# Start of the kernel reworked: a dedicated first projection chunk with finer loads and pinned ACT/DVE order, a smaller constant table, split vector load, and a later row-scale broadcast

A Trainium2 kernel in Tile, reviewed for correctness before it was run.

## The reference

~~~python
import math
import jax, jax.numpy as jnp
from jax import lax
import numpy as np
D_MODEL = 2048
BATCH = 1
SEQ = 256
DEPTH = 1
PLE_DIM = 256
D_MIX = D_MODEL
MLSTM_HEADS = 4
MLSTM_HEAD_DIM = (D_MIX // 2) // MLSTM_HEADS
MLSTM_WIDTH = MLSTM_HEADS * MLSTM_HEAD_DIM
MLSTM_CHUNK = 64
FOX_HEADS = 8
FOX_HEAD_DIM = (D_MIX - MLSTM_WIDTH) // FOX_HEADS
FOX_WIDTH = FOX_HEADS * FOX_HEAD_DIM
FOX_BLOCK = 128
D_FF = ((8 * D_MODEL // 3 + 255) // 256) * 256
CONV_WIDTH = 3
EPS = 1e-6
IN_SIZES = (MLSTM_WIDTH, MLSTM_WIDTH, MLSTM_WIDTH, MLSTM_WIDTH, MLSTM_HEADS, MLSTM_HEADS,
            FOX_WIDTH, FOX_WIDTH, FOX_WIDTH, FOX_HEADS)
IN_TOTAL = sum(IN_SIZES)
def rms_norm(x, g):
    xf = x.astype(jnp.float32)
    y = xf * lax.rsqrt(jnp.mean(xf * xf, axis=-1, keepdims=True) + EPS)
    return (y * g.astype(jnp.float32)).astype(x.dtype)
def mlstm_chunkwise(q, k, v, ig, lf):
    B, H, S, d = q.shape
    L = MLSTM_CHUNK
    nc = S // L
    k = k * (d ** -0.5)
    def to_chunks(t):
        return jnp.moveaxis(t.reshape((B, H, nc, L) + t.shape[3:]), 2, 0)
    qc, kc, vc = to_chunks(q), to_chunks(k), to_chunks(v)
    igc = to_chunks(ig)
    bc = jnp.cumsum(to_chunks(lf), axis=-1)
    causal = jnp.tril(jnp.ones((L, L), dtype=bool))
    def step(carry, inp):
        C, n, m = carry
        qi, ki, vi, ii, bi = inp
        inter = bi + m[..., None]
        D = jnp.where(causal, bi[..., :, None] - bi[..., None, :] + ii[..., None, :], -jnp.inf)
        m_comb = jnp.maximum(inter, jnp.max(D, axis=-1))
        w_intra = jnp.exp(D - m_comb[..., None])
        w_inter = jnp.exp(inter - m_comb)
        s = jnp.einsum('bhtd,bhsd->bhts', qi, ki) * w_intra
        num = jnp.einsum('bhts,bhsv->bhtv', s, vi) + w_inter[..., None] * jnp.einsum('bhtk,bhkv->bhtv', qi, C)
        den = jnp.sum(s, axis=-1) + w_inter * jnp.einsum('bhtk,bhk->bht', qi, n)
        h = num / jnp.maximum(jnp.abs(den), jnp.exp(-m_comb))[..., None]
        bL = bi[..., -1]
        g = bL[..., None] - bi + ii
        m_new = jnp.maximum(bL + m, jnp.max(g, axis=-1))
        wk = jnp.exp(g - m_new[..., None])
        decay = jnp.exp(bL + m - m_new)
        C = decay[..., None, None] * C + jnp.einsum('bhsk,bhsv->bhkv', ki * wk[..., None], vi)
        n = decay[..., None] * n + jnp.einsum('bhs,bhsk->bhk', wk, ki)
        return (C, n, m_new), h
    init = (jnp.zeros((B, H, d, d), jnp.float32), jnp.zeros((B, H, d), jnp.float32),
            jnp.zeros((B, H), jnp.float32))
    _, hs = lax.scan(step, init, (qc, kc, vc, igc, bc))
    return jnp.moveaxis(hs, 0, 2).reshape(B, H, S, d)
def forgetting_attention(q, k, v, logf):
    B, S, H, d = q.shape
    nb = S // FOX_BLOCK
    F = jnp.cumsum(logf, axis=1).transpose(0, 2, 1)
    kt = k.transpose(0, 2, 1, 3)
    vt = v.transpose(0, 2, 1, 3)
    qb = q.reshape(B, nb, FOX_BLOCK, H, d).transpose(1, 0, 3, 2, 4)
    Fq = F.reshape(B, H, nb, FOX_BLOCK).transpose(2, 0, 1, 3)
    kpos = jnp.arange(S)
    scale = d ** -0.5
    def one_block(args):
        qi, Fqi, bi = args
        qpos = bi * FOX_BLOCK + jnp.arange(FOX_BLOCK)
        s = jnp.einsum('bhqd,bhkd->bhqk', qi, kt, preferred_element_type=jnp.float32) * scale
        s = s + Fqi[..., None] - F[:, :, None, :]
        s = jnp.where(kpos[None, :] <= qpos[:, None], s, -jnp.inf)
        pr = jax.nn.softmax(s, axis=-1)
        return jnp.einsum('bhqk,bhkd->bhqd', pr.astype(vt.dtype), vt)
    out = lax.map(one_block, (qb, Fq, jnp.arange(nb)))
    return out.transpose(1, 0, 3, 2, 4).reshape(B, S, H * d)
def causal_dwconv(a, w, b):
    y = lax.conv_general_dilated(a, w[:, None, :].astype(a.dtype), window_strides=(1,),
                                 padding=[(CONV_WIDTH - 1, 0)],
                                 dimension_numbers=('NWC', 'WIO', 'NWC'),
                                 feature_group_count=a.shape[-1])
    return y + b.astype(a.dtype)
def first_inputs(seed: int = 0) -> dict:
    key = jax.random.key(seed)
    ks = jax.random.split(key, 20)
    nrm = jax.random.normal
    f32 = jnp.float32
    x = nrm(ks[0], (BATCH, SEQ, D_MODEL), f32)
    p = nrm(ks[1], (DEPTH, BATCH, SEQ, PLE_DIM), f32)
    mix_norm_g = 1.0 + 0.02 * nrm(ks[2], (DEPTH, D_MODEL), f32)
    w_in = nrm(ks[3], (DEPTH, D_MODEL, IN_TOTAL), f32) * D_MODEL ** -0.5
    m_i_bias = 0.1 * nrm(ks[4], (DEPTH, MLSTM_HEADS), f32)
    m_f_bias = jnp.linspace(3.0, 6.0, MLSTM_HEADS, dtype=f32)[None, :] + 0.01 * nrm(ks[5], (DEPTH, MLSTM_HEADS), f32)
    mlstm_gate_bias = jnp.concatenate([m_i_bias, m_f_bias], axis=-1)
    mlstm_out_g = 1.0 + 0.02 * nrm(ks[6], (DEPTH, MLSTM_WIDTH), f32)
    fox_q_g = 1.0 + 0.02 * nrm(ks[7], (DEPTH, FOX_HEAD_DIM), f32)
    fox_k_g = 1.0 + 0.02 * nrm(ks[8], (DEPTH, FOX_HEAD_DIM), f32)
    fox_f_bias = jnp.linspace(1.0, 5.0, FOX_HEADS, dtype=f32)[None, :] + 0.01 * nrm(ks[9], (DEPTH, FOX_HEADS), f32)
    w_out = nrm(ks[10], (DEPTH, D_MIX, D_MODEL), f32) * D_MIX ** -0.5
    ffn_norm_g = 1.0 + 0.02 * nrm(ks[11], (DEPTH, D_MODEL), f32)
    w_up = nrm(ks[12], (DEPTH, D_MODEL, 2 * D_FF), f32) * D_MODEL ** -0.5
    conv_w = nrm(ks[13], (DEPTH, CONV_WIDTH, D_FF), f32) * CONV_WIDTH ** -0.5
    conv_b = 0.02 * nrm(ks[14], (DEPTH, D_FF), f32)
    w_down = nrm(ks[15], (DEPTH, D_FF, D_MODEL), f32) * D_FF ** -0.5
    ple_norm_g = 1.0 + 0.02 * nrm(ks[16], (DEPTH, D_MODEL), f32)
    w_ple_gate = nrm(ks[17], (DEPTH, D_MODEL, D_MODEL), f32) * D_MODEL ** -0.5
    w_ple_proj = nrm(ks[18], (DEPTH, PLE_DIM, D_MODEL), f32) * PLE_DIM ** -0.5
    return {"x": x, "p": p, "mix_norm_g": mix_norm_g, "w_in": w_in,
            "mlstm_gate_bias": mlstm_gate_bias, "mlstm_out_g": mlstm_out_g,
            "fox_q_g": fox_q_g, "fox_k_g": fox_k_g, "fox_f_bias": fox_f_bias,
            "w_out": w_out, "ffn_norm_g": ffn_norm_g, "w_up": w_up, "conv_w": conv_w,
            "conv_b": conv_b, "w_down": w_down, "ple_norm_g": ple_norm_g,
            "w_ple_gate": w_ple_gate, "w_ple_proj": w_ple_proj}
def first_block(x, p, mix_norm_g, w_in, mlstm_gate_bias, mlstm_out_g, fox_q_g, fox_k_g, fox_f_bias,
              w_out, ffn_norm_g, w_up, conv_w, conv_b, w_down, ple_norm_g, w_ple_gate, w_ple_proj):
    B, S, _ = x.shape
    f32 = jnp.float32
    split_points = np.cumsum(IN_SIZES)[:-1].tolist()
    for i in range(DEPTH):
        h = rms_norm(x, mix_norm_g[i])
        z = h @ w_in[i]
        mq, mk, mv, mo, mi, mf, fq, fk, fv, ff = jnp.split(z, split_points, axis=-1)
        def heads_a(t):
            return t.reshape(B, S, MLSTM_HEADS, MLSTM_HEAD_DIM).transpose(0, 2, 1, 3).astype(f32)
        ig = (mi + mlstm_gate_bias[i, :MLSTM_HEADS]).astype(f32).transpose(0, 2, 1)
        lf = jax.nn.log_sigmoid((mf + mlstm_gate_bias[i, MLSTM_HEADS:]).astype(f32)).transpose(0, 2, 1)
        ha = mlstm_chunkwise(heads_a(mq), heads_a(mk), heads_a(mv), ig, lf)
        ha = rms_norm(ha.transpose(0, 2, 1, 3), mlstm_out_g[i].reshape(MLSTM_HEADS, MLSTM_HEAD_DIM))
        ha = (ha.reshape(B, S, MLSTM_WIDTH) * jax.nn.sigmoid(mo.astype(f32))).astype(x.dtype)
        qb = rms_norm(fq.reshape(B, S, FOX_HEADS, FOX_HEAD_DIM), fox_q_g[i])
        kb = rms_norm(fk.reshape(B, S, FOX_HEADS, FOX_HEAD_DIM), fox_k_g[i])
        vb = fv.reshape(B, S, FOX_HEADS, FOX_HEAD_DIM)
        logf = jax.nn.log_sigmoid((ff + fox_f_bias[i]).astype(f32))
        hb = forgetting_attention(qb, kb, vb, logf).astype(x.dtype)
        x = x + jnp.concatenate([ha, hb], axis=-1) @ w_out[i]
        h = rms_norm(x, ffn_norm_g[i])
        u = h @ w_up[i]
        a, g = jnp.split(u, 2, axis=-1)
        a = causal_dwconv(a, conv_w[i], conv_b[i])
        x = x + (jax.nn.gelu(a, approximate=False) * g) @ w_down[i]
        gate = jax.nn.sigmoid(rms_norm(x, ple_norm_g[i]) @ w_ple_gate[i])
        x = x + gate * (p[i].astype(x.dtype) @ w_ple_proj[i])
    return x
D_MIX_2 = D_MODEL
CONV_W = D_MIX_2 // 2
CONV_GROUPS = 16
GLA_HEADS = 4
GLA_DV = D_MIX_2 - CONV_W
HEAD_V = GLA_DV // GLA_HEADS
GLA_DK = GLA_DV // 2
HEAD_K = GLA_DK // GLA_HEADS
GATE_RANK = 16
GATE_TAU = 16
CHUNK = 64
CONV_K = 3
D_FF_2 = 5632
D_IN = 3 * CONV_W + 2 * GLA_DK + 2 * GLA_DV + GATE_RANK
def rmsnorm(x, w):
    x32 = x.astype(jnp.float32)
    y = x32 * lax.rsqrt(jnp.mean(x32 * x32, axis=-1, keepdims=True) + EPS)
    return (y * w.astype(jnp.float32)).astype(x.dtype)
def causal_dwconv3(u, w):
    s = u.shape[1]
    up = jnp.pad(u, ((0, 0), (CONV_K - 1, 0), (0, 0)))
    return up[:, :s] * w[0] + up[:, 1:s + 1] * w[1] + up[:, 2:] * w[2]
def gla_chunked(q, k, v, log_a):
    bsz, s, h, dk = q.shape
    dv = v.shape[-1]
    nc = s // CHUNK
    def to_chunks(t):
        return t.reshape(bsz, nc, CHUNK, h, t.shape[-1]).transpose(1, 0, 3, 2, 4).astype(jnp.float32)
    mask = jnp.tril(jnp.ones((CHUNK, CHUNK), dtype=bool))[None, None, :, :, None]
    def step(state, inp):
        qc, kc, vc, gc = inp
        b = jnp.cumsum(gc, axis=2)
        diff = b[:, :, :, None, :] - b[:, :, None, :, :]
        decay = jnp.exp(jnp.where(mask, diff, -jnp.inf))
        scores = jnp.einsum('bhid,bhjd,bhijd->bhij', qc, kc, decay)
        o = jnp.einsum('bhij,bhje->bhie', scores, vc) + jnp.einsum('bhid,bhde->bhie', qc * jnp.exp(b), state)
        b_last = b[:, :, -1:, :]
        state = jnp.exp(b_last[:, :, 0, :])[..., None] * state + jnp.einsum(
            'bhjd,bhje->bhde', kc * jnp.exp(b_last - b), vc)
        return state, o
    state0 = jnp.zeros((bsz, h, dk, dv), jnp.float32)
    _, o = lax.scan(step, state0, (to_chunks(q), to_chunks(k), to_chunks(v), to_chunks(log_a)))
    return o.transpose(1, 0, 3, 2, 4).reshape(bsz, s, h, dv)
def hybrid_mixer(h, w_in, conv_w, gate_w2, gate_b, gla_norm_w, w_out):
    bsz, s, _ = h.shape
    proj = h @ w_in
    splits = np.cumsum([CONV_W, CONV_W, CONV_W, GLA_DK, GLA_DK, GLA_DV, GLA_DV])
    cb, cc, cx, q, k, v, r, a_lr = jnp.split(proj, splits, axis=-1)
    y_conv = cb * causal_dwconv3(cc * cx, conv_w)
    log_a = jax.nn.log_sigmoid((a_lr @ gate_w2 + gate_b).astype(jnp.float32)) / GATE_TAU
    q = q.reshape(bsz, s, GLA_HEADS, HEAD_K) * (HEAD_K ** -0.5)
    k = k.reshape(bsz, s, GLA_HEADS, HEAD_K)
    v = v.reshape(bsz, s, GLA_HEADS, HEAD_V)
    log_a = log_a.reshape(bsz, s, GLA_HEADS, HEAD_K)
    o = gla_chunked(q, k, v, log_a).astype(h.dtype)
    o = rmsnorm(o, gla_norm_w) * jax.nn.silu(r.reshape(bsz, s, GLA_HEADS, HEAD_V))
    y_gla = o.reshape(bsz, s, GLA_DV)
    return jnp.concatenate([y_conv, y_gla], axis=-1) @ w_out
def conv_ffn(h, w_up, ffn_conv_w, w_down):
    u = causal_dwconv3(h @ w_up, ffn_conv_w)
    g, val = jnp.split(u, 2, axis=-1)
    return (jax.nn.silu(g) * val) @ w_down
def second_inputs(seed: int = 0) -> dict:
    key = jax.random.key(seed)
    ks = jax.random.split(key, 20)
    n = jax.random.normal
    f = jnp.float32
    L = DEPTH
    return {
        "x": n(ks[0], (BATCH, SEQ, D_MODEL), f),
        "c": n(ks[1], (BATCH, D_MODEL), f),
        "w_mod": n(ks[2], (L, D_MODEL, 6 * D_MODEL), f) * (0.5 * D_MODEL ** -0.5),
        "b_mod": 0.01 * n(ks[3], (L, 6 * D_MODEL), f),
        "mix_pre_w": 1.0 + 0.05 * n(ks[4], (L, D_MODEL), f),
        "mix_post_w": 1.0 + 0.05 * n(ks[5], (L, D_MODEL), f),
        "w_in": n(ks[6], (L, D_MODEL, D_IN), f) * D_MODEL ** -0.5,
        "conv_w": n(ks[7], (L, CONV_K, CONV_W), f) * CONV_K ** -0.5,
        "gate_w2": n(ks[8], (L, GATE_RANK, GLA_DK), f) * GATE_RANK ** -0.5,
        "gate_b": 0.01 * n(ks[9], (L, GLA_DK), f),
        "gla_norm_w": 1.0 + 0.05 * n(ks[10], (L, HEAD_V), f),
        "w_out": n(ks[11], (L, D_MIX_2, D_MODEL), f) * D_MIX_2 ** -0.5,
        "ffn_pre_w": 1.0 + 0.05 * n(ks[12], (L, D_MODEL), f),
        "ffn_post_w": 1.0 + 0.05 * n(ks[13], (L, D_MODEL), f),
        "w_up": n(ks[14], (L, D_MODEL, 2 * D_FF_2), f) * D_MODEL ** -0.5,
        "ffn_conv_w": n(ks[15], (L, CONV_K, 2 * D_FF_2), f) * CONV_K ** -0.5,
        "w_down": n(ks[16], (L, D_FF_2, D_MODEL), f) * D_FF_2 ** -0.5,
    }
def second_block(x, c, w_mod, b_mod, mix_pre_w, mix_post_w, w_in, conv_w, gate_w2, gate_b, gla_norm_w,
              w_out, ffn_pre_w, ffn_post_w, w_up, ffn_conv_w, w_down):
    c_act = jax.nn.silu(c)
    for l in range(DEPTH):
        mod = (c_act @ w_mod[l] + b_mod[l])[:, None, :]
        sh_m, sc_m, g_m, sh_f, sc_f, g_f = jnp.split(mod, 6, axis=-1)
        h = rmsnorm(x, mix_pre_w[l]) * (1 + sc_m) + sh_m
        y = hybrid_mixer(h, w_in[l], conv_w[l], gate_w2[l], gate_b[l], gla_norm_w[l], w_out[l])
        x = x + g_m * rmsnorm(y, mix_post_w[l])
        h = rmsnorm(x, ffn_pre_w[l]) * (1 + sc_f) + sh_f
        y = conv_ffn(h, w_up[l], ffn_conv_w[l], w_down[l])
        x = x + g_f * rmsnorm(y, ffn_post_w[l])
    return x
def setup_inputs(seed=0):
    out = dict(first_inputs(seed))
    for name, value in second_inputs(seed + 1).items():
        if name != "x":
            out[name + "_2"] = value
    return out
def reference(
    x, p, mix_norm_g, w_in, mlstm_gate_bias, mlstm_out_g, fox_q_g, fox_k_g, fox_f_bias, w_out,
    ffn_norm_g, w_up, conv_w, conv_b, w_down, ple_norm_g, w_ple_gate, w_ple_proj, c_2, w_mod_2,
    b_mod_2, mix_pre_w_2, mix_post_w_2, w_in_2, conv_w_2, gate_w2_2, gate_b_2, gla_norm_w_2,
    w_out_2, ffn_pre_w_2, ffn_post_w_2, w_up_2, ffn_conv_w_2, w_down_2,
):
    x = first_block(
        x, p, mix_norm_g, w_in, mlstm_gate_bias, mlstm_out_g, fox_q_g, fox_k_g, fox_f_bias,
        w_out, ffn_norm_g, w_up, conv_w, conv_b, w_down, ple_norm_g, w_ple_gate, w_ple_proj,
    )
    return second_block(
        x, c_2, w_mod_2, b_mod_2, mix_pre_w_2, mix_post_w_2, w_in_2, conv_w_2, gate_w2_2,
        gate_b_2, gla_norm_w_2, w_out_2, ffn_pre_w_2, ffn_post_w_2, w_up_2, ffn_conv_w_2,
        w_down_2,
    )
_drawn_inputs = setup_inputs
def setup_inputs(seed=0):
    import zlib
    import numpy as np
    out = dict(_drawn_inputs(seed))
    spreads = {}
    factors = {'mlstm_out_g': 7.127,
     'fox_q_g': 8.0,
     'fox_k_g': 8.0,
     'ffn_norm_g': 3.949,
     'conv_b': 5.588,
     'ple_norm_g': 200.0,
     'b_mod_2': 4.752,
     'mix_pre_w_2': 12.787,
     'mix_post_w_2': 42.672,
     'gate_w2_2': 3.214,
     'gate_b_2': 200.0,
     'gla_norm_w_2': 200.0,
     'ffn_pre_w_2': 19.517,
     'ffn_post_w_2': 43.632}
    for name, (base, spread) in spreads.items():
        noise = np.random.default_rng([zlib.crc32(name.encode()), seed]).standard_normal(out[name].shape)
        drawn = base * np.exp(spread * noise) if base else spread * noise
        out[name] = __import__('jax').numpy.asarray(drawn.astype(out[name].dtype))
    for name, factor in factors.items():
        out[name] = (out[name] * factor).astype(out[name].dtype)
    return out
~~~

## The kernel before

This version passed the check below.

Parts that the change does not touch are left out, as marked.

~~~python
from contextlib import ExitStack
import numpy as np
import concourse.bacc as bacc
import concourse.bass as bass
import concourse.tile as tile
from concourse import mybir
from concourse.bass_utils import run_bass_kernel_spmd
F32 = mybir.dt.float32
F32R = mybir.dt.float32r
U8 = mybir.dt.uint8
AF = mybir.ActivationFunctionType
ALU = mybir.AluOpType
AX = mybir.AxisListType
PSUM = bass.MemoryType.PSUM
P = 128
S = 256
D = 2048
NT = 16
DFF = 5632
EPS = 1e-6
NEG = -1.0e30
RD = D ** -0.5
LEVELS = (64, 32, 16, 8, 4, 2, 1)
VEC = {}
_n = 0
for _name, _w in (
    ("mixg", 16), ("ffng", 16), ("pleg", 16), ("cb1", 44), ("cw1", 132), ("fqg", 1), ("fkg", 1),
    ("bmod", 96), ("mpre", 16), ("mpost", 16), ("fpre", 16), ("fpost", 16), ("cw2", 24),
    ("gb2", 4), ("fcw2", 264),
):
    VEC[_name] = (_n, _w)
    _n += _w
NVEC = _n
CIDP, CTRI, CMASK = 0, 384, 768
NCONST1 = 384
CIDENT = CIDP + 128
NCONST = 768 + 256
def constants():
    c = np.zeros((P, NCONST), np.float32)
    i = np.arange(P)
    tri = (i[:, None] <= i[None, :]).astype(np.float32)
    c[:, CTRI + 128:CTRI + 256] = tri
    c[:, CTRI + 256:CTRI + 384] = 1.0
    c[i, CIDP + 128 + i] = 1.0
    c[:, CMASK + 128:CMASK + 256] = np.where(i[:, None] >= i[None, :], 0.0, NEG)
    m = np.zeros((P, 8, P), np.float32)
    for n, s in enumerate(LEVELS):
        b = i // (2 * s)
        f = (i // s) % 2
        m[:, n] = (b[:, None] == b[None, :]) & (f[:, None] == 0) & (f[None, :] == 1)
    m[i, 7, i] = 1
    return c, m.reshape(P, 1024)
CH = ((0, 512), (512, 1024), (1024, 1536), (1536, 1792), (1792, 2048))
RATES = (0.31, 0.32, 0.15)
def kgroup(n):
    return 4 if n > 256 else 8
class Lazy:
    def __init__(self, src, order):
        self.src, self.order = src, order
    def __len__(self):
        return len(self.order)
    def __getitem__(self, i):
        return self.src[self.order[i]]
class Kernel:
    def __init__(self, nc, tc, ctx, I, out):
        self.nc, self.tc, self.I, self.out = nc, tc, I, out
        ent = ctx.enter_context
        self.raw_p = ent(tc.tile_pool(name="raw", bufs=3))
        self.hl_p = ent(tc.tile_pool(name="hl", bufs=4))
        self.m_p = ent(tc.tile_pool(name="m", bufs=1))
        self.t2_p = ent(tc.tile_pool(name="t2", bufs=4))
        self.sm_p = ent(tc.tile_pool(name="sm", bufs=4))
        self.c_p = ent(tc.tile_pool(name="c", bufs=1))
        self.dr_p = ent(tc.tile_pool(name="dr", bufs=1, space=bass.MemoryType.DRAM))
        self.mm_p = ent(tc.tile_pool(name="mm", bufs=2, space=PSUM))
        self.sd_p = ent(tc.tile_pool(name="sd", bufs=4, space=PSUM))
# ... lines 77 to 82 left out
        self.ready = set()
    def nm(self, s):
        self.uid += 1
        return f"{s}{self.uid}"
    def T(self, slot):
        tag = {"p0": "S0", "p1": "S1"}.get(slot, f"T{slot}")
        return self.m_p.tile([P, 2, S], F32R, tag=tag, name=self.nm("T"))
    def TF(self, slot, shape=None):
        return self.m_p.tile(shape or [P, 512], F32, tag=f"T{slot}", name=self.nm("TF"))
    def SL(self, slot, shape):
        return self.m_p.tile(shape, F32, tag=f"S{slot}", name=self.nm("S"))
    def t2(self, shape=None):
        return self.t2_p.tile(shape or [P, 512], F32, tag="t2", name=self.nm("t2"))
    def sm(self, w, tag=None, rows=P):
        return self.sm_p.tile([rows, w], F32, tag=tag or f"sm{w}", name=self.nm("sm"), bufs=2 if w > 64 else 4)
    def cst(self, shape, dt=F32):
        n = self.nm("c")
        return self.c_p.tile(shape, dt, tag=n, name=n)
    def side(self):
        return self.sd_p.tile([P, 512], F32, tag="sd", name=self.nm("sd"))
    def main(self):
        t = self.mm_p.tile([P, 2, 512], F32, tag="mm", name=self.nm("mm"))
        return [t[:, i] for i in range(2)]
    def mm(self, out, lhsT, rhs, start=True, stop=True, after=None, skip=False):
        i = self.nc.tensor.matmul(out, lhsT, rhs, start=start, stop=stop, skip_group_check=skip)
        if after is not None:
            self.tc.add_manual_dep(
                i.ins, after.ins.name,
                mybir.DependencyInfo(mybir.DependencyClass.NoSync, mybir.DependencyReason.DATA),
                reason="issue order")
        return i
    def vec(self, name, i=None):
        o, w = VEC[name]
        if i is None:
            return self.vecs[:, o:o + w]
        return self.vecs[:, o + i:o + i + 1]
    def act(self, out, in_, f=AF.Copy, **kw):
        return self.nc.scalar.activation(out, in_, f, **kw)
    def wgroup(self, flat, off, kk, n):
        nc = self.nc
        raw = self.raw_p.tile([P, 2048], F32, tag="raw", name=self.nm("raw"))
        nc.sync.dma_start(raw[:, :kk * n], flat[off:off + P * kk * n].rearrange("(p f) -> p f", p=P))
        res = []
        step = 1024 // n
        for k0 in range(0, kk, step):
            k1 = min(kk, k0 + step)
            w = (k1 - k0) * n
            hi = self.hl_p.tile([P, 1024], F32R, tag="hi", name=self.nm("hi"))
            lo = self.hl_p.tile([P, 1024], F32R, tag="lo", name=self.nm("lo"))
            self.act(hi[:, :w], raw[:, k0 * n:k1 * n])
            nc.vector.tensor_tensor(lo[:, :w], raw[:, k0 * n:k1 * n], hi[:, :w].bitcast(F32), ALU.subtract)
            for k in range(k1 - k0):
                res.append((hi[:, k * n:(k + 1) * n], lo[:, k * n:(k + 1) * n]))
        self.gv_acc += self.gv_rate * kk * n / 2048
        while self.gv_acc >= 1.0:
            self.gv_acc -= 1.0
            self.gemv_step()
        return res
    def pump(self):
        for t in self.tasks[:self.pump_n]:
            if next(t, "end") == "end":
                self.tasks.remove(t)
    def drain(self):
        while self.tasks:
            self.pump()
    def add(self, *gens):
        self.tasks += gens
    def chunkA(self, flat, off, n, Ts, pre=None, hold=False):
        ps = self.main()
        KT = len(Ts)
        k = 0
        while k < KT:
            kk = min(kgroup(n), KT - k)
            if pre is not None:
                pre(k // 4)
            if hold:
                self.gv_acc -= self.gv_rate * kk * n / 2048
            ws = self.wgroup(flat, off, kk, n)
            if pre is not None:
                if k < 12:
                    self.load_x(k // 4 + 1)
                else:
                    self.late_constants(self.cs)
            for wh, wl in ws:
                t = Ts[k]
                for tb in range(2):
                    hh, hl = t[:, 0, tb * P:(tb + 1) * P], t[:, 1, tb * P:(tb + 1) * P]
                    o = ps[tb][:, :n]
                    self.mm(o, hh, wh, start=k == 0, stop=False)
                    self.mm(o, hh, wl, start=False, stop=False)
                    self.mm(o, hl, wh, start=False, stop=k == KT - 1)
                k += 1
            off += P * kk * n
            self.pump()
        return ps, off
    def chunkB(self, flat, off, Ts):
        ps = self.mm_p.tile([P, 2, 512], F32, tag="mm", name=self.nm("mm"))
        KT = len(Ts)
        k = 0
        while k < KT:
            kk = min(8, KT - k)
            for wh, wl in self.wgroup(flat, off, kk, 256):
                while Ts[k] is None:
                    self.pump()
                t = Ts[k]
                for b in range(2):
                    c = slice(b * P, (b + 1) * P)
                    self.mm(ps[:, b], wh[:, c], t, start=k == 0, stop=False)
                    self.mm(ps[:, b, 0:S], wl[:, c], t[:, 0], start=False, stop=k == KT - 1)
                k += 1
            off += P * kk * 256
            self.pump()
        return ps, off
    def halves(self, out, ps):
        self.act(out, ps[:, :, S:2 * S])
        self.nc.vector.tensor_tensor(out, out, ps[:, :, 0:S], ALU.add)
    def gemv_step(self):
# ... lines 200 to 204 left out
        raw = self.raw_p.tile([P, 2048], F32, tag="raw", name=self.nm("graw"))
        nc.sync.dma_start(raw, self.I["w_mod"][j])
        for i in range(2):
            cs = slice(1024 * i, 1024 * (i + 1))
            nc.vector.scalar_tensor_tensor(raw[:, cs], raw[:, cs], 1.0, self.c_bc[:, cs], ALU.mult, ALU.mult,
                                           accum_out=self.mod[j // 16][:, i, j % 16:j % 16 + 1])
    def rstd(self, out, ssq, n, width):
        nc = self.nc
        w = ssq.shape[-1]
        t = self.sm(w, tag=f"rs{w}")
        nc.gpsimd.tensor_scalar(t, ssq, 1.0 / width, EPS, ALU.mult, ALU.add)
        nc.gpsimd.tensor_tensor(out, t, self.nhalf[:, :w], ALU.pow)
    def square_acc(self, in_, acc, **kw):
        j = self.t2()
        self.act(j[:, :in_.free_size()] if False else j[:, :in_.shape[-1]], in_, AF.Square, accum_out=acc, **kw)
    def rstd_rows_task(self):
        yield
        yield
        self.rstd_rows(self.xrs)
    def rstd_rows(self, rstd):
        nc = self.nc
        ps = self.side()
        for tb in range(2):
            dg = self.sm(P, tag="diag")
            nc.vector.tensor_scalar(dg, self.ident, rstd[:, tb:tb + 1], None, ALU.mult)
            self.mm(ps[:, tb * P:(tb + 1) * P], self.ones, dg)
        nc.vector.tensor_copy(self.rbc, ps[:, :S])
    def transposed(self, src, slots, scale=None, bias=None):
        nc = self.nc
        res = []
        for j0 in range(0, len(slots), 2):
            js = range(j0, min(j0 + 2, len(slots)))
            ps = self.side()
            for j in js:
                for tb in range(2):
                    nc.tensor.transpose(ps[:, (j - j0) * S + tb * P:(j - j0) * S + (tb + 1) * P],
                                        src(j, tb), self.ident)
            for j in js:
                res.append(self.split(ps[:, (j - j0) * S:(j - j0 + 1) * S], slots[j],
                                      scale(j) if scale else None, bias(j) if bias else None))
        return res
    def split(self, v, slot, scale=None, bias=None):
        nc = self.nc
        t = self.T(slot)
        hi, lo = t[:, 0], t[:, 1]
        if bias is not None:
            f = self.sm(S, tag="sp")
            self.act(f, v, AF.Identity, scale=scale, bias=bias)
            nc.vector.tensor_copy(hi, f)
            nc.vector.tensor_tensor(lo, f, hi.bitcast(F32), ALU.subtract)
        elif scale is not None:
            self.act(hi, v, scale=scale)
            nc.vector.scalar_tensor_tensor(lo, v, scale, hi.bitcast(F32), ALU.mult, ALU.subtract)
        else:
            self.act(hi, v)
            nc.vector.tensor_tensor(lo, v, hi.bitcast(F32), ALU.subtract)
        return t
    def logsig(self, out, z, tmp):
        nc = self.nc
        nc.vector.scalar_tensor_tensor(tmp, z, -1.0, z, ALU.mult, ALU.max)
        self.act(tmp, tmp, AF.Exp, scale=-1.0)
        self.act(tmp, tmp, AF.Ln, bias=self.one1)
        nc.vector.scalar_tensor_tensor(out, z, 0.0, tmp, ALU.min, ALU.subtract)
    def prologue(self):
        nc, I = self.nc, self.I
        self.x = self.m_p.tile([P, 2, D], F32, tag="x", name="x")
        self.xss = self.cst([P, 2, 6])
        nc.gpsimd.memset(self.xss, EPS)
        self.vecs = self.cst([P, NVEC])
        cs = self.cs = self.cst([P, NCONST])
        nc.sync.dma_start(cs[:, :NCONST1], I["consts"][:, :NCONST1])
        self.xr = I["x"].rearrange("(b p) d -> p b d", p=P)
        self.load_x(0)
        nc.scalar.dma_start(self.vecs, I["vecs"])
        self.ident = cs[:, CIDENT:CIDENT + P]
        self.tri = cs[:, CTRI:CTRI + 384]
        self.idp = cs[:, CIDP:CIDP + 384]
        self.cmask2 = cs[:, CMASK:CMASK + 2 * P]
        self.cmask = cs[:, CMASK + P:CMASK + 2 * P]
        self.ones = self.tri[:, 256:384]
        self.one1 = self.ones[:, 0:1]
        self.nhalf = self.cst([P, 16])
        nc.gpsimd.memset(self.nhalf, -0.5)
        self.rbc = self.cst([P, S])
        self.mod = [self.cst([P, 2, 16]) for _ in range(6)]
        self.xrs = self.cst([P, 2])
    def load_x(self, c):
        cs = slice(c * 512, (c + 1) * 512)
        self.nc.sync.dma_start(self.x[:, :, cs], self.xr[:, :, cs])
    def late_constants(self, cs):
        nc, I = self.nc, self.I
        nc.sync.dma_start(cs[:, NCONST1:], I["consts"][:, NCONST1:])
        self.gbias = self.cst([P, 16])
        nc.sync.dma_start(self.gbias, I["gbias"].partition_broadcast(P))
    def level_masks(self):
        nc = self.nc
        self.lmask = self.cst([P, 8, P], U8)
        raw = self.raw_p.tile([P, 2048], F32, tag="raw", name=self.nm("raw"))
        nc.sync.dma_start(raw[:, :1024], self.I["lmask"])
        nc.vector.tensor_copy(self.lmask, raw[:, :1024].rearrange("p (n t) -> p n t", n=8))
    def warm_up(self):
        z = self.t2()
        self.nc.vector.memset(z, 0.0)
        ps = self.side()
        for i in range(3):
            self.mm(ps, z[:, 0:P], z)
    def xstat(self, c):
        c0, c1 = CH[c]
        for tb in range(2):
            self.square_acc(self.x[:, tb, c0:c1], self.xss[:, tb, c:c + 1], scale=RD)
    def xrstd(self):
        s = self.sm(2, tag="xs")
        self.nc.vector.tensor_reduce(s, self.xss, AX.X, ALU.add)
        self.nc.gpsimd.tensor_tensor(self.xrs, s, self.nhalf[:, :2], ALU.pow)
    def xT(self, c, slots, vname):
        k0 = 4 * c
        return self.transposed(
            lambda j, tb: self.x[:, tb, (k0 + j) * P:(k0 + j + 1) * P],
            slots[k0:k0 + 4], scale=lambda j: self.vec(vname, k0 + j))
    def xT_task(self, c, vname, hT):
        for k0 in range(CH[c][0] // P, CH[c][1] // P, 2):
            yield
            hT[k0:k0 + 2] = self.transposed(
                lambda j, tb, k0=k0: self.x[:, tb, (k0 + j) * P:(k0 + j + 1) * P],
                [k0, k0 + 1], scale=lambda j, k0=k0: self.vec(vname, k0 + j))
    def mixer1(self):
        nc, I = self.nc, self.I
        Ts = []
        def pre(g):
            if g == 0:
                self.warm_up()
            Ts.extend(self.xT(g, list(range(16)), "mixg"))
            if g:
                self.xstat(g - 1)
        xrs = self.xrs
        W = I["w_in"]
        off = 0
        v = self.SL(0, [P, 2, 1024])
        G = self.cst([P, 2, 16])
        col = 0
        for n in (348, 346, 346):
            ps, off = self.chunkA(W, off, n, Lazy(Ts, range(16)), pre if col == 0 else None)
            if col == 0:
                self.xstat(3)
                self.xstat(4)
                self.xrstd()
                self.rstd_rows(self.xrs)
            for tb in range(2):
                a = 0
                if col == 0:
                    a = 16
                    nc.vector.scalar_tensor_tensor(G[:, tb], ps[tb][:, 0:16], xrs[:, tb:tb + 1],
                                                   self.gbias, ALU.mult, ALU.add)
                self.act(v[:, tb, col + a - 16:col + n - 16], ps[tb][:, a:n], scale=xrs[:, tb:tb + 1])
            if col == 0:
                self.add(self.gates(G))
            col += n
        self.c_bc = self.SL(3, [P, D])
        nc.sync.dma_start(self.c_bc, I["c"].partition_broadcast(P))
        self.act(self.c_bc, self.c_bc, AF.Silu)
        self.gv_rate = RATES[0]
        gq = self.cst([P, 1])
        nc.vector.tensor_scalar(gq, self.vec("fqg", 0), float(128 ** -0.5), None, ALU.mult)
        fT = {}
        self.level_masks()
        for w, base, g in (("q", 16, gq), ("k", 20, self.vec("fkg", 0))):
            for c in range(2):
                ps, off = self.chunkA(W, off, 512, Ts)
                dst = [self.TF(base + 2 * c + i, [P, 2, S]) for i in range(2)]
                fT[w, 2 * c], fT[w, 2 * c + 1] = dst
                t = self.fox_qk(ps, dst, g, (w, c))
                next(t)
                self.add(t)
        out = [None] * 16
        for h in range(8):
            self.add(self.fox_head(h, fT["q", h // 2][:, h % 2], fT["k", h // 2][:, h % 2], v, out))
        self.W = {}
        mT = {}
        mk = self.SL(1, [P, 8, S])
        for w in ("q", "k"):
            for h in range(4):
                ps, off = self.chunkB(W, off, Ts)
                if w == "q":
                    dst = self.TF(32 + h, [P, 2, S])
                else:
                    dst = mk[:, 2 * h:2 * h + 2]
                mT[w, h] = dst
# ... lines 392 to 401 left out
        for c in range(2):
            ps, off = self.chunkA(W, off, 512, Ts)
            for tb in range(2):
                self.act(mv[:, tb, c * 512:(c + 1) * 512], ps[tb], scale=xrs[:, tb:tb + 1])
        self.mgb = [self.TF(36 + i) for i in range(2)]
        for i in range(2):
            nc.sync.dma_start(self.mgb[i], I["mlstm_g"][i * 512:(i + 1) * 512].partition_broadcast(P))
        for c in range(2):
            ps, off = self.chunkA(W, off, 512, Ts)
            for tb in range(2):
                o = go[:, tb, c * 512:(c + 1) * 512]
                self.act(o, ps[tb], AF.Sigmoid, scale=xrs[:, tb:tb + 1])
                nc.vector.tensor_tensor(o, o, self.mgb[c], ALU.mult)
            for h in (2 * c, 2 * c + 1):
                self.add(self.mlstm_out(h, sT, mv, go, out))
        order = list(range(8, 16)) + list(range(8))
        off = 0
        self.hT = [None] * 16
        lazy = Lazy(out, order)
        for c, (c0, c1) in enumerate(CH):
            ps, off = self.chunkA(I["w_out"], off, c1 - c0, lazy, hold=c > 2)
            self.add_x(c, ps)
            self.xstat(c)
            self.add(self.xT_task(c, "ffng", self.hT))
        self.xrstd()
        self.add(self.rstd_rows_task())
    def add_x(self, c, ps):
        c0, c1 = CH[c]
        for tb in range(2):
            xs = self.x[:, tb, c0:c1]
            self.nc.vector.tensor_tensor(xs, xs, ps[tb][:, :c1 - c0], ALU.add)
    def gates(self, G):
        nc = self.nc
        lf = self.cst([P, 2, 12])
        nl = self.cst([P, 2, 12])
        self.logsig(lf, G[:, :, 4:16], nl)
        nc.vector.tensor_scalar(nl, lf, -1.0, None, ALU.mult)
        yield
        ps = self.side()
        z = ps[:12, :S]
        self.mm(z, nl[:, 0], self.tri[:, 128:384], start=True, stop=False)
        self.mm(z, nl[:, 1], self.tri[:, 0:256], start=False, stop=True)
        pi = self.side()
        for tb in range(2):
            nc.tensor.transpose(pi[:4, tb * P:(tb + 1) * P], G[:, tb, 0:4], self.ident)
        t = self.t2([12, S])
        nc.vector.tensor_copy(t, z)
        nc.vector.tensor_tensor(t[0:4], t[0:4], pi[:4, :S], ALU.add)
        d = self.dr_p.tile([12, S], F32, tag="rows", name="rows")
        nc.gpsimd.dma_start(d, t)
        self.fbias = self.SL(2, [P, 8, S])
        nc.gpsimd.dma_start(self.fbias, d[4:12].partition_broadcast(P))
        self.mbias = [self.TF(36 + i, [P, 2, S]) for i in range(2)]
        for i in range(2):
            nc.gpsimd.dma_start(self.mbias[i], d[2 * i:2 * i + 2].partition_broadcast(P))
        yield
        pf = self.side()
        self.mm(pf[:, 0:12], self.tri[:, 128:256], lf[:, 0])
        self.mm(pf[:, 12:24], self.ones, lf[:, 0], start=True, stop=False)
        self.mm(pf[:, 12:24], self.tri[:, 128:256], lf[:, 1], start=False, stop=True)
        self.Fn = self.cst([P, 2, 12])
        nc.vector.tensor_copy(self.Fn, pf[:, 0:24].rearrange("p (b h) -> p b h", b=2))
    def fox_qk(self, ps, dst, g, key):
        nc = self.nc
        zs = []
        for tb in range(2):
            z = self.t2()
            zs.append(z)
            self.act(z, ps[tb], scale=self.xrs[:, tb:tb + 1])
            sq = self.t2()
            self.act(sq, z, AF.Square)
            yield
            ss = self.sm(4, tag="fss")
            nc.vector.tensor_reduce(ss, sq.rearrange("p (h d) -> p h d", h=4), AX.X, ALU.add)
# ... lines 476 to 479 left out
        for tb in range(2):
            yield
            pt = self.side()
            for h in range(4):
                nc.tensor.transpose(pt[:, h * P:(h + 1) * P], zs[tb][:, h * P:(h + 1) * P], self.ident)
            for i in range(2):
                self.act(dst[i][:, :, tb * P:(tb + 1) * P],
                         pt[:, i * S:(i + 1) * S].rearrange("p (h t) -> p h t", h=2), scale=g)
        self.ready.add(key)
    def fox_head(self, h, qT, kT, v, out):
        nc = self.nc
        while ("q", h // 4) not in self.ready or ("k", h // 4) not in self.ready:
            yield
        ps = self.side()
        last = None
        for o, tb, n in ((0, 0, 128), (128, 1, 256)):
            last = self.mm(ps[:, o:o + n], qT[:, tb * P:(tb + 1) * P], kT[:, :n], after=last)
        p = self.t2([P, 384])
        mx = self.sm(2, tag="fmx")
# ... lines 499 to 505 left out
        nc.vector.tensor_reduce(mx[:, 1:2], p[:, 128:384], AX.X, ALU.max, negate=True)
        yield
        self.act(p[:, 0:128], p[:, 0:128], AF.Exp, bias=mx[:, 0:1], accum_out=su[:, 0:1])
        self.act(p[:, 128:384], p[:, 128:384], AF.Exp, bias=mx[:, 1:2], accum_out=su[:, 1:2])
        nc.vector.reciprocal(su, su)
        nc.vector.tensor_scalar(p[:, 0:128], p[:, 0:128], su[:, 0:1], None, ALU.mult)
        nc.vector.tensor_scalar(p[:, 128:384], p[:, 128:384], su[:, 1:2], None, ALU.mult)
        yield
        pT = self.tr384(p)
        yield
        po = self.side()
        a = self.mm(po[:, 0:128], v[:, 0, h * P:(h + 1) * P], pT[:, 0:128])
        a = self.mm(po[:, 128:256], v[:, 0, h * P:(h + 1) * P], pT[:, 128:256], start=True, stop=False, after=a)
        self.mm(po[:, 128:256], v[:, 1, h * P:(h + 1) * P], pT[:, 256:384], start=False, stop=True)
        out[8 + h] = self.split(po[:, 0:256], 24 + h)
    def tr384(self, p):
# ... lines 522 to 527 left out
    def mlstm_weights(self, h):
# ... lines 529 to 539 left out
        nc.vector.tensor_scalar(mx, mx, -1.0, None, ALU.mult)
        yield
        self.act(w[:, 0:128], w[:, 0:128], AF.Exp, bias=mx[:, 0:1])
        self.act(w[:, 128:384], w[:, 128:384], AF.Exp, bias=mx[:, 1:2])
        em = self.cst([P, 2])
        self.act(em, mx, AF.Exp)
        self.W[h] = w, em
    def mlstm_scores(self, h, qT, kT, sT):
# ... lines 548 to 550 left out
        for o, tb, n in ((0, 0, 128), (128, 1, 256)):
            for d in range(2):
                last = self.mm(ps[:, o:o + n], qT[:, d, tb * P:(tb + 1) * P], kT[:, d, :n],
                               start=d == 0, stop=d == 1, after=last)
        w, em = self.W[h]
# ... lines 556 to 558 left out
        nc.vector.scalar_tensor_tensor(w[:, 128:384], ps[:, 128:384], 1.0 / 16, w[:, 128:384], ALU.mult, ALU.mult,
                                       accum_out=den[:, 1:2])
        r = self.cst([P, 2])
        nc.vector.scalar_tensor_tensor(r, den, -1.0, den, ALU.mult, ALU.max)
        nc.vector.tensor_tensor(r, r, em, ALU.max)
        nc.vector.reciprocal(r, r)
        yield
        ps = self.side()
        for i in range(3):
# ... lines 568 to 570 left out
    def mlstm_out(self, h, sT, mv, go, out):
        nc = self.nc
        sT, r = sT[h]
        hs = slice(h * S, (h + 1) * S)
        ps = self.side()
        a = self.mm(ps[:, 0:256], sT[:, 0:128], mv[:, 0, hs])
        a = self.mm(ps[:, 256:512], sT[:, 128:256], mv[:, 0, hs], start=True, stop=False, after=a)
        self.mm(ps[:, 256:512], sT[:, 256:384], mv[:, 1, hs], start=False, stop=True)
        yield
        ss = self.sm(2, tag="mss")
        for tb in range(2):
            self.square_acc(ps[:, tb * S:(tb + 1) * S], ss[:, tb:tb + 1], scale=r[:, tb:tb + 1])
        rs = self.sm(2, tag="mrs")
        self.rstd(rs, ss, 2, 256)
        nc.gpsimd.tensor_tensor(rs, rs, r, ALU.mult)
        z = self.t2([P, 2, S])
        for tb in range(2):
            nc.vector.scalar_tensor_tensor(z[:, tb], ps[:, tb * S:(tb + 1) * S], rs[:, tb:tb + 1],
                                           go[:, tb, hs], ALU.mult, ALU.mult)
        yield
        out[2 * h:2 * h + 2] = self.transposed(lambda j, tb: z[:, tb, j * P:(j + 1) * P], [16 + 2 * h, 17 + 2 * h])
    def ffn1(self):
        nc, I = self.nc, self.I
        Ts = self.hT
        rb = self.rbc.unsqueeze(1).to_broadcast([P, 4, S])
        offu = offd = 0
        ugs = self.SL(2, [P, 2, 2, 2, S])
        for half in range(2):
            gT = []
            for c in range(11):
                ug = ugs[:, c % 2]
                for b in range(2):
                    ps, offu = self.chunkB(I["w_up"], offu, Ts)
                    self.halves(ug[:, :, b], ps)
                u4 = ug.rearrange("p i b t -> p (i b) t")
                nc.vector.tensor_tensor(u4, u4, rb, ALU.mult)
                t = self.t2()
                for b in range(2):
                    blk = half * 22 + 2 * c + b
                    tt = t[:, b * S:(b + 1) * S]
                    w = [self.vec("cw1", j * 44 + blk) for j in range(3)]
                    self.conv3(tt, ug[:, 0, b], w)
                    self.act(tt, tt, AF.Gelu, bias=self.vec("cb1", blk))
                g = ug[:, 1].rearrange("p b t -> p (b t)")
                nc.vector.tensor_tensor(g, g, t, ALU.mult)
# ... lines 616 to 619 left out
            for c, (c0, c1) in enumerate(CH):
                ps, offd = self.chunkA(I["w_down"], offd, c1 - c0, gT, hold=c > 2 and half == 1)
                self.add_x(c, ps)
                if half == 1:
                    if c == 0:
                        self.hT = [None] * 16
                    self.xstat(c)
                    self.add(self.xT_task(c, "pleg", self.hT))
        self.xrstd()
    def p_task(self):
        pn = self.t2([P, 2, S])
        self.nc.sync.dma_start(pn, self.I["p"].rearrange("(b p) d -> p b d", p=P))
        yield
        yield
        self.pT = self.transposed(lambda j, tb: pn[:, tb, j * P:(j + 1) * P], ["p0", "p1"])
    def conv3(self, out, u, w):
        nc = self.nc
        self.act(out, u, scale=w[2])
        nc.vector.scalar_tensor_tensor(out[:, 1:S], u[:, 0:S - 1], w[1], out[:, 1:S], ALU.mult, ALU.add)
        nc.vector.scalar_tensor_tensor(out[:, 2:S], u[:, 0:S - 2], w[0], out[:, 2:S], ALU.mult, ALU.add)
    def ple(self):
        nc, I = self.nc, self.I
        Ts = self.hT
        offg = offp = 0
        for c, (c0, c1) in enumerate(CH):
            w = c1 - c0
            ps, offg = self.chunkA(I["w_ple_gate"], offg, w, Ts, hold=c > 2)
            pp, offp = self.chunkA(I["w_ple_proj"], offp, w, self.pT, hold=c > 2)
            for tb in range(2):
                g = self.t2()[:, :w]
                self.act(g, ps[tb][:, :w], AF.Sigmoid, scale=self.xrs[:, tb:tb + 1])
                nc.vector.tensor_tensor(g, g, pp[tb][:, :w], ALU.mult)
                xs = self.x[:, tb, c0:c1]
                nc.vector.tensor_tensor(xs, xs, g, ALU.add)
            self.xstat(c)
        self.xrstd()
    def mods(self, half, which):
        nc = self.nc
        last = 48 * half + (48 if which == 2 else 32)
        while self.gv_next < last:
            self.gemv_step()
        for i in (2,) if which == 2 else (0, 1):
# ... lines 662 to 665 left out
            o = VEC["bmod"][0] + 16 * j
            nc.vector.tensor_tensor(m, m, self.vecs[:, o:o + 16], ALU.add)
            if i == 1:
                nc.vector.scalar_tensor_tensor(m, m, 1.0, self.vec(("mpre", "fpre")[half]), ALU.add, ALU.mult)
            elif i == 2:
                nc.vector.tensor_tensor(m, m, self.vec(("mpost", "fpost")[half]), ALU.mult)
                ps = self.side()
                nc.tensor.transpose(ps[:16, :P], m, self.ident)
                t = self.sm_p.tile([16, P], F32, tag="gwt", name=self.nm("gwt"), bufs=1)
                nc.vector.tensor_copy(t, ps[:16, :P])
                d = self.dr_p.tile([16, P], F32, tag=f"gw{half}", name=self.nm("gw"))
                nc.gpsimd.dma_start(d, t)
                self.gw = d
    def gate_rows(self, c0, c1):
        t = self.t2()[:, :c1 - c0]
        self.nc.gpsimd.dma_start(t.rearrange("p (k j) -> p k j", j=P),
                                 self.gw[c0 // P:c1 // P].partition_broadcast(P))
        return t
    def modT(self, slots, o):
        nc = self.nc
        res = []
        for c0, c1 in ((0, 256), (256, 512), (512, 1024), (1024, 1536), (1536, 2048)):
            z = []
            k0 = c0 // P
            for tb in range(2):
                t = self.t2()[:, :c1 - c0]
                nc.vector.tensor_scalar(t, self.x[:, tb, c0:c1], self.xrs[:, tb:tb + 1], None, ALU.mult)
                z.append(t)
            res += self.transposed(lambda j, tb: z[tb][:, j * P:(j + 1) * P], slots[k0:c1 // P],
                                   scale=lambda j: self.mod[o + 1][:, 0, k0 + j:k0 + j + 1],
                                   bias=lambda j: self.mod[o][:, 0, k0 + j:k0 + j + 1])
        return res
    def mixer2(self):
        nc, I = self.nc, self.I
        Ts = self.modT(list(range(16, 32)), 0)
        W = I["w_in2"]
        off = 0
        rs = self.SL(0, [P, 2, 1024])
        v = self.SL(1, [P, 2, 1024])
        self.pt = self.SL(2, [P, 4, 384])
        nc.gpsimd.memset(self.pt, 0.0)
        al = self.sm(32, tag="al")
        glaw = self.TF(2, [P, S])
        nc.sync.dma_start(glaw, I["gla_w"].partition_broadcast(P))
        gw2 = self.TF(0, [16, 512])
        nc.sync.dma_start(gw2, I["gate_w2"])
        col = 0
        for n in (348, 346, 346):
            ps, off = self.chunkA(W, off, n, Ts, hold=col == 0)
            for tb in range(2):
                a = 0
                if col == 0:
                    a = 16
                    self.act(al[:, tb * 16:tb * 16 + 16], ps[tb][:, 0:16])
                self.act(rs[:, tb, col + a - 16:col + n - 16], ps[tb][:, a:n], AF.Silu)
            col += n
        b = [self.TF(32 + j) for j in range(2)]
        self.add(self.gla_gates(al, gw2, b))
# ... lines 724 to 727 left out
        for i, base in enumerate((34, 36)):
            for j in range(2):
                ps, off = self.chunkB(W, off, Ts)
                t = self.TF(base + j)
                self.halves(t.rearrange("p (b t) -> p b t", b=2), ps)
                if i == 0:
                    self.act(t, t, scale=float(128 ** -0.5))
                qk.append(t)
        out = [None] * 16
        for j in range(2):
            self.add(self.gla_scores(b[j], qk[j], qk[2 + j], j))
        for c in range(2):
            ps, off = self.chunkA(W, off, 512, Ts)
            for tb in range(2):
                self.act(v[:, tb, c * 512:(c + 1) * 512], ps[tb])
        for h in range(4):
            self.add(self.gla_out(h, v, rs, out))
        for c in range(4):
            t = []
            for j in range(3):
                ps, off = self.chunkB(W, off, Ts)
                t.append(self.t2([P, 2, S]))
                self.halves(t[j], ps)
                if j == 1:
                    y = self.t2([P, 2, S])
                    nc.vector.tensor_tensor(t[0], t[0], t[1], ALU.mult)
                    for b_ in range(2):
                        self.conv3(y[:, b_], t[0][:, b_], [self.vec("cw2", i * 8 + 2 * c + b_) for i in range(3)])
            nc.vector.tensor_tensor(y, y, t[2], ALU.mult)
            for b_ in range(2):
# ... lines 758 to 933 left out
def pack(w, chunks, kperm=None):
    K, C = w.shape
    KT = K // P
# ... lines 937 to 953 left out
def layout(x, p, mix_norm_g, w_in, mlstm_gate_bias, mlstm_out_g, fox_q_g, fox_k_g, fox_f_bias, w_out,
# ... lines 955 to 967 left out
    W = a(w_in)[0]
# ... lines 969 to 994 left out
def kernel(**inputs):
    arrays = {k: np.ascontiguousarray(v) for k, v in layout(**inputs).items()}
    nc = bacc.Bacc("TRN2", target_bir_lowering=False, num_devices=1)
    I = {k: nc.dram_tensor(k, v.shape, mybir.dt.from_np(v.dtype), kind="ExternalInput").ap()
         for k, v in arrays.items()}
    out = nc.dram_tensor("out_0_dram", (S, D), F32, kind="ExternalOutput").ap()
# ... lines 1001 to 1010 left out
~~~

## The change

The change aims to shorten the start-up, before the first matmuls of `w_in` can run. It shrinks the constant block to the plain identity, triangle and mask, and loads only the identity and the 16 `mixg` columns up front, on the ACT queue. A new `first_chunk` interleaves x and weight loads (half-size in the first group) with transposes, hi/lo splits and matmuls in pairs of K-tiles, with ACT and DVE held to program order by `manual_schedule`. Work not needed at once is moved later: the rest of `vecs`, the other constants, and `rstd_rows`, which becomes a pumped task.

~~~diff
--- before.py
+++ after.py
@@ -30,19 +30,18 @@
 ):
     VEC[_name] = (_n, _w)
     _n += _w
 NVEC = _n
-CIDP, CTRI, CMASK = 0, 384, 768
-NCONST1 = 384
-CIDENT = CIDP + 128
-NCONST = 768 + 256
+CIDENT, CTRI, CMASK = 0, 128, 512
+NCONST1 = 128
+NCONST = 512 + 256
 def constants():
     c = np.zeros((P, NCONST), np.float32)
     i = np.arange(P)
     tri = (i[:, None] <= i[None, :]).astype(np.float32)
     c[:, CTRI + 128:CTRI + 256] = tri
     c[:, CTRI + 256:CTRI + 384] = 1.0
-    c[i, CIDP + 128 + i] = 1.0
+    c[i, CIDENT + i] = 1.0
     c[:, CMASK + 128:CMASK + 256] = np.where(i[:, None] >= i[None, :], 0.0, NEG)
     m = np.zeros((P, 8, P), np.float32)
     for n, s in enumerate(LEVELS):
         b = i // (2 * s)
@@ -146,25 +145,17 @@
         while self.tasks:
             self.pump()
     def add(self, *gens):
         self.tasks += gens
-    def chunkA(self, flat, off, n, Ts, pre=None, hold=False):
+    def chunkA(self, flat, off, n, Ts, hold=False):
         ps = self.main()
         KT = len(Ts)
         k = 0
         while k < KT:
             kk = min(kgroup(n), KT - k)
-            if pre is not None:
-                pre(k // 4)
             if hold:
                 self.gv_acc -= self.gv_rate * kk * n / 2048
-            ws = self.wgroup(flat, off, kk, n)
-            if pre is not None:
-                if k < 12:
-                    self.load_x(k // 4 + 1)
-                else:
-                    self.late_constants(self.cs)
-            for wh, wl in ws:
+            for wh, wl in self.wgroup(flat, off, kk, n):
                 t = Ts[k]
                 for tb in range(2):
                     hh, hl = t[:, 0, tb * P:(tb + 1) * P], t[:, 1, tb * P:(tb + 1) * P]
                     o = ps[tb][:, :n]
@@ -266,37 +257,72 @@
         self.act(tmp, tmp, AF.Ln, bias=self.one1)
         nc.vector.scalar_tensor_tensor(out, z, 0.0, tmp, ALU.min, ALU.subtract)
     def prologue(self):
         nc, I = self.nc, self.I
+        self.nhalf = self.cst([P, 16])
+        nc.gpsimd.memset(self.nhalf, -0.5)
         self.x = self.m_p.tile([P, 2, D], F32, tag="x", name="x")
         self.xss = self.cst([P, 2, 6])
         nc.gpsimd.memset(self.xss, EPS)
         self.vecs = self.cst([P, NVEC])
         cs = self.cs = self.cst([P, NCONST])
-        nc.sync.dma_start(cs[:, :NCONST1], I["consts"][:, :NCONST1])
         self.xr = I["x"].rearrange("(b p) d -> p b d", p=P)
-        self.load_x(0)
-        nc.scalar.dma_start(self.vecs, I["vecs"])
+        nc.scalar.dma_start(cs[:, :NCONST1], I["consts"][:, :NCONST1])
+        nc.scalar.dma_start(self.vecs[:, 0:16], I["vecs"][:, 0:16])
+        self.act(self.cst([P, 1]), self.nhalf[:, 0:1], AF.Square)
         self.ident = cs[:, CIDENT:CIDENT + P]
         self.tri = cs[:, CTRI:CTRI + 384]
-        self.idp = cs[:, CIDP:CIDP + 384]
         self.cmask2 = cs[:, CMASK:CMASK + 2 * P]
         self.cmask = cs[:, CMASK + P:CMASK + 2 * P]
         self.ones = self.tri[:, 256:384]
         self.one1 = self.ones[:, 0:1]
-        self.nhalf = self.cst([P, 16])
-        nc.gpsimd.memset(self.nhalf, -0.5)
         self.rbc = self.cst([P, S])
         self.mod = [self.cst([P, 2, 16]) for _ in range(6)]
         self.xrs = self.cst([P, 2])
-    def load_x(self, c):
-        cs = slice(c * 512, (c + 1) * 512)
-        self.nc.sync.dma_start(self.x[:, :, cs], self.xr[:, :, cs])
+    def load_x(self, c0, c1):
+        self.nc.sync.dma_start(self.x[:, :, c0:c1], self.xr[:, :, c0:c1])
     def late_constants(self, cs):
         nc, I = self.nc, self.I
+        nc.sync.dma_start(self.vecs[:, 16:], I["vecs"][:, 16:])
         nc.sync.dma_start(cs[:, NCONST1:], I["consts"][:, NCONST1:])
         self.gbias = self.cst([P, 16])
         nc.sync.dma_start(self.gbias, I["gbias"].partition_broadcast(P))
+    def first_chunk(self, flat, n, Ts):
+        nc = self.nc
+        ps = self.main()
+        self.warm_up()
+        for g in range(4):
+            raw = self.raw_p.tile([P, 2048], F32, tag="raw", name=self.nm("raw"))
+            src = flat[P * 4 * n * g:P * 4 * n * (g + 1)].rearrange("(p f) -> p f", p=P)
+            if g == 0:
+                for h in range(2):
+                    self.load_x(h * 256, h * 256 + 256)
+                    nc.sync.dma_start(raw[:, 2 * n * h:2 * n * (h + 1)], src[:, 2 * n * h:2 * n * (h + 1)])
+            else:
+                self.load_x(g * 512, g * 512 + 512)
+                nc.sync.dma_start(raw[:, :4 * n], src)
+            for h in range(2):
+                k0 = 4 * g + 2 * h
+                Ts += self.transposed(
+                    lambda j, tb: self.x[:, tb, (k0 + j) * P:(k0 + j + 1) * P],
+                    [k0, k0 + 1], scale=lambda j: self.vec("mixg", k0 + j))
+                hi = self.hl_p.tile([P, 1024], F32R, tag="hi", name=self.nm("hi"))
+                lo = self.hl_p.tile([P, 1024], F32R, tag="lo", name=self.nm("lo"))
+                r = raw[:, 2 * n * h:2 * n * (h + 1)]
+                self.act(hi[:, :2 * n], r)
+                nc.vector.tensor_tensor(lo[:, :2 * n], r, hi[:, :2 * n].bitcast(F32), ALU.subtract)
+                for j in range(2):
+                    wh, wl = hi[:, j * n:(j + 1) * n], lo[:, j * n:(j + 1) * n]
+                    for tb in range(2):
+                        c = slice(tb * P, (tb + 1) * P)
+                        t = Ts[k0 + j]
+                        o = ps[tb][:, :n]
+                        self.mm(o, t[:, 0, c], wh, start=k0 + j == 0, stop=False)
+                        self.mm(o, t[:, 0, c], wl, start=False, stop=False)
+                        self.mm(o, t[:, 1, c], wh, start=False, stop=k0 + j == 15)
+            if g > 1:
+                self.xstat(g - 2)
+        return ps, P * 16 * n
     def level_masks(self):
         nc = self.nc
         self.lmask = self.cst([P, 8, P], U8)
         raw = self.raw_p.tile([P, 2048], F32, tag="raw", name=self.nm("raw"))
@@ -315,13 +341,8 @@
     def xrstd(self):
         s = self.sm(2, tag="xs")
         self.nc.vector.tensor_reduce(s, self.xss, AX.X, ALU.add)
         self.nc.gpsimd.tensor_tensor(self.xrs, s, self.nhalf[:, :2], ALU.pow)
-    def xT(self, c, slots, vname):
-        k0 = 4 * c
-        return self.transposed(
-            lambda j, tb: self.x[:, tb, (k0 + j) * P:(k0 + j + 1) * P],
-            slots[k0:k0 + 4], scale=lambda j: self.vec(vname, k0 + j))
     def xT_task(self, c, vname, hT):
         for k0 in range(CH[c][0] // P, CH[c][1] // P, 2):
             yield
             hT[k0:k0 + 2] = self.transposed(
@@ -329,27 +350,24 @@
                 [k0, k0 + 1], scale=lambda j, k0=k0: self.vec(vname, k0 + j))
     def mixer1(self):
         nc, I = self.nc, self.I
         Ts = []
-        def pre(g):
-            if g == 0:
-                self.warm_up()
-            Ts.extend(self.xT(g, list(range(16)), "mixg"))
-            if g:
-                self.xstat(g - 1)
         xrs = self.xrs
         W = I["w_in"]
         off = 0
         v = self.SL(0, [P, 2, 1024])
         G = self.cst([P, 2, 16])
         col = 0
         for n in (348, 346, 346):
-            ps, off = self.chunkA(W, off, n, Lazy(Ts, range(16)), pre if col == 0 else None)
             if col == 0:
-                self.xstat(3)
-                self.xstat(4)
+                with self.tc.manual_schedule(engines={mybir.EngineType.Activation, mybir.EngineType.DVE}):
+                    ps, off = self.first_chunk(W, n, Ts)
+                self.late_constants(self.cs)
+                for c in (2, 3, 4):
+                    self.xstat(c)
                 self.xrstd()
-                self.rstd_rows(self.xrs)
+            else:
+                ps, off = self.chunkA(W, off, n, Ts)
             for tb in range(2):
                 a = 0
                 if col == 0:
                     a = 16
@@ -358,8 +376,9 @@
                 self.act(v[:, tb, col + a - 16:col + n - 16], ps[tb][:, a:n], scale=xrs[:, tb:tb + 1])
             if col == 0:
                 self.add(self.gates(G))
             col += n
+        self.add(self.rstd_rows_task())
         self.c_bc = self.SL(3, [P, D])
         nc.sync.dma_start(self.c_bc, I["c"].partition_broadcast(P))
         self.act(self.c_bc, self.c_bc, AF.Silu)
         self.gv_rate = RATES[0]
@@ -435,8 +454,9 @@
         lf = self.cst([P, 2, 12])
         nl = self.cst([P, 2, 12])
         self.logsig(lf, G[:, :, 4:16], nl)
         nc.vector.tensor_scalar(nl, lf, -1.0, None, ALU.mult)
+        yield
         yield
         ps = self.side()
         z = ps[:12, :S]
         self.mm(z, nl[:, 0], self.tri[:, 128:384], start=True, stop=False)
~~~

## The check

The check is the build for the chip, then a run in the instruction-level simulator with its race detector on. The run must end, and the outputs must be finite and agree with the reference within bounds. The ways it can end:

A. it passes
B. a data race: two accesses to the same memory (SBUF, PSUM or DRAM) that nothing orders, a PSUM bank conflict among them
C. a semaphore race: a wait that different increments can meet, or an increment or clear that is not ordered with a wait and can change what the wait sees
D. deadlock or hang: instructions wait on each other for ever, whether the build finds the cycle, the simulator stops, or the run times out
E. NaN or inf turns up in an output or on the way
F. wrong values: finite, but they differ from the reference by more than the check allows
G. a read of memory that was never written or still holds another tile's data, or an access out of bounds
H. the build refuses the kernel: no space, an operand or instruction that the hardware rules do not allow, or a check of the builder such as low-precision accumulation
I. the chip stops the program with an error

## The review, before the run

**Constant layout.** The columns are now identity 0–127, zeros 128–255, triangle 256–383, ones 384–511, zeros 512–639, mask 640–767.
- `tri = cs[:, 128:512]`, `ones = tri[:, 256:384]` and `cmask2 = cs[:, 512:768]` match what `constants()` fills.
- `NCONST` is 768. The views keep their inner offsets, so `self.tri[:, 128:384]` and `self.tri[:, 0:256]` in `gates` mean the same as before.

**Split loads.**
- `mixg` is the first entry of `VEC`, at (0, 16), so `vecs[:, 0:16]` covers every `vec("mixg", k)`. The remainder `vecs[:, 16:]` does not overlap it.
- Inside `first_chunk` only `ident`, `mixg`, `x` and the weights are read.
- `ones`, `one1`, `tri` and `gbias` are first used after `late_constants`, which precedes `xrstd`, the `G` computation and `gates`.

**x and raw coverage.**
- For g=0, `load_x(0,256)` and `load_x(256,512)` cover K-tiles 0–1 and 2–3 before their transposes. Later groups load 512 columns each.
- With n=348, a half group is 696 columns (at most 1024 in `hi`/`lo`) and a whole group is 1392 (at most 2048 in `raw`).
- The old `wgroup` used kk=4 and step 1024//348 = 2, so packing and pairing are unchanged. The returned offset `P * 16 * n` equals the old four steps of `P*4*n`.

**Accumulation.** Each `ps[tb]` is its own bank. `start` is set once, at k=0 on the first product, and `stop` once, at k=15 on the third. Products and order match the old loop.

**Python binding.** `Ts +=` extends the caller's list in place, so the next two `chunkA` calls see 16 tiles. The lambdas capture `k0`, but `transposed` calls them at once.

**Slots under the pinned order.**
- `raw` has 3 buffers and 4 groups. The fourth takes group 0's slot, whose `hi`/`lo` readers all come earlier in the code.
- `hi` and `lo` have 4 buffers each for 8 pairs, each consumed by its own matmuls before the next pair is written.
- `sd` has 4 buffers, taken by `warm_up` and eight transposes, each evacuated at once.
- `t2` takes the warm-up tile and four `xstat` scratches in the region, none kept.
- Program order therefore satisfies every slot release. Pinning ACT and DVE to that order adds no cycle.

**PSUM sharing.** `split` runs ACT hi0, DVE lo0, ACT hi1, DVE lo1 on one bank. The Trainium skill's "PSUM — Partial Sum Buffer" page says overlapping reads by two engines on one bank and quadrant collide. The dependency tracker serializes same-bank pairs, as it did before. The pinned order (hi0, hi1 on ACT; lo0, lo1 on DVE) agrees with that chain.

**Statistics.** `xstat(0)` and `xstat(1)` run at g=2 and g=3, and 2, 3, 4 run afterwards. All five columns are written before `xrstd`, and column 5 keeps EPS.

**Delayed `rbc`.**
- `gates` now needs four `next` calls and gets eight pumps in the two 346-wide chunks.
- `rstd_rows_task` then needs three `next` calls and gets four pumps in the first fox chunk. It is finished even if only one task is pumped at a time.
- `rbc` corrects mLSTM q/k from `chunkB`, after all four fox chunks. The `fox_qk` tasks are added after it has gone, and it takes no `t2` tile, so it leaves their four `t2` buffers undisturbed.

**GEMV pacing.** `first_chunk` skips the `gv_acc` update. `gv_rate` is set to `RATES[0]` only after these chunks, and `c_bc` does not exist earlier, so the rate must already be zero here.

**Table warm-up.** `self.act(self.cst([P, 1]), self.nhalf[:, 0:1], AF.Square)` reads a value memset earlier. Its output is unused, which is harmless.

**Least trust.** The least certain line is `self.tc.manual_schedule(engines={mybir.EngineType.Activation, mybir.EngineType.DVE})`. Its exact rules are not visible: it could refuse the region or interact with slot allocation. Second is the removal of `self.idp`, `xT` and the `pre` argument. No visible line still uses them, but some code is hidden, and a remaining use would stop the build.

Chances: A 0.81, B 0.03, C 0.01, D 0.05, E 0.01, F 0.02, G 0.02, H 0.05, I 0.00.

Forecast: A

## The result

The version passed the check. It also gave the right result on a Trainium2 chip.

## Which parts matter

Each of these was run through the same check:

- the change without its part at lines 34 to 44 (from `CIDP, CTRI, CMASK = 0, 384, 768`) of the kernel before: passed the check

## Why

The version passed the build, the simulator with its race detector, and a run on a chip. The reading below explains why. Only one part was also run left out.

**Constant table.** All printed users reach the table by name, among them `cs[:, CIDENT:CIDENT + P]`, `cs[:, CTRI:CTRI + 384]`, `cs[:, CMASK:CMASK + 2 * P]` and `cs[:, CMASK + P:CMASK + 2 * P]`. `constants()` fills it through the same names. The run without the part at lines 34 to 44 kept the old 1024-column table and passed. There `CIDENT` is 128 and `NCONST1` is 384, so the early load still covers the identity. The smaller table is therefore neither needed for correctness nor harmful to it. An `NCONST1` that ended before the identity did would have let the transposes read unwritten columns (not run).

**Split vector load.** The first chunk scales by `self.vec("mixg", k0 + j)`, which is columns 0–15 because `mixg` is the first entry of `VEC`. `nc.scalar.dma_start(self.vecs[:, 0:16], I["vecs"][:, 0:16])` covers exactly these. Had another name stood first, some of the scaling would have read columns not yet loaded (not run).

**Late constants.** `self.late_constants(self.cs)` stands after `first_chunk` and before the first use of `gbias`, `one1`, `tri` and `ones` in the visible code. Of the constant table and `vecs`, `first_chunk` itself reads only `ident` and `mixg`. Using `ones` before that call would have read columns with no load yet (not run).

**Pinned ACT and DVE order.** A pinned order deadlocks if an instruction waits for a slot whose release needs a later instruction on the same engine.
- Four groups share three `raw` slots. The fourth load waits for the first group's two ACT casts and two DVE subtracts, all earlier in code order.
- Eight pairs share four slots each of `hi` and `lo`. The fifth pair waits for the subtract and the matmuls of the first, whose inputs are all produced earlier in code order.
- Warm-up and four `xstat` scratches take five `t2` tiles over four slots. The fifth can take the warm-up tile's slot once the warm-up matmuls are done.
- Warm-up and eight `transposed` calls take nine `sd` tiles over four slots. Each transpose bank is read at once by `split`.

Placing all eight weight casts before the first `split` would have closed a cycle: the fifth cast waits for the first pair's matmuls, which need a `split` that stands later on the pinned ACT (not run).

**One bank, two readers.** `split` reads a transpose bank from ACT and then DVE, twice per pair. The dependency through `hi` orders each DVE read after its ACT read. Same-bank tracking orders the second ACT read after the first DVE read. The pinned order agrees with that chain.

**Accumulation.** `start=k0 + j == 0` is true for one product per bank, and `stop=k0 + j == 15` for one. Setting start per group would have discarded earlier sums (not run). The packed weights are still read as four blocks of `P*4*n`, and `P * 16 * n` is the same final offset.

**Deferred row scale.** `rstd_rows_task` needs three `next` calls. Each 512-wide fox chunk pumps four times, so `rbc` is written within the first of them. In the printed code it is read only in `ffn1`, after a second such task has been added. A reader issued before the first task had run would have met unwritten memory (not run).

**Not settled.** The rules of `manual_schedule` are not printed, and it was not left out alone. The use of `rbc` inside the omitted part of `mixer1` cannot be checked from the text. No timing is shown, so whether the start became shorter is unknown.

## On a chip

The check's race detector already looks for unordered accesses to a shared PSUM bank and reported none. On a chip this matters because the Trainium skill's page "PSUM — Partial Sum Buffer" says a collision is not stalled but raises an error and can return wrong data. Here the chip run gave the right result, which settles correctness for that run. Nothing shown measures the start-up time.

## The review in hindsight

The forecast was right. The step that decided it was the slot count under the pinned order, which ended "Program order therefore satisfies every slot release". It answered a plausible failure, a deadlock over slots, with buffer numbers. The count of `next` calls against pumps did the same for the deferred `rbc`.

There is one real flaw. The review states as fact that "`rbc` corrects mLSTM q/k from `chunkB`", but the lines after that `chunkB` call are left out. The only printed reader of `rbc` is in `ffn1`. The sentence should have been marked as an inference; the conclusion did not suffer.

The doubts about `manual_schedule` and the removed `self.idp` were fair. The build accepted both.

## What to carry to other kernels

When engines are pinned to program order, count each tag's first writes against its buffers, and check that every release comes from an instruction earlier in code order. When a load is split or deferred, list what is read before the later half and match it to columns. When inline work becomes a pumped task, count its `next` calls against the pumps before its first reader. When a table is shrunk, check that filler, loader and every view use the same names, and that the early load reaches every column read before the late one.
